# A change to a kernel

A Trainium2 kernel in raw Bass. Each change is traced through the code before it is run; then its result is given, and at the end why.

## The inputs

From the reference program:

~~~python
D_MODEL = 1024
BATCH = 1
SEQ = 256
DEPTH = 1
LRU_WIDTH = 1024
LRU_BLOCKS = 16
LRU_BLOCK_W = LRU_WIDTH // LRU_BLOCKS
CONV_WIDTH = 4
LRU_C = 8.0
HEAD_DIM = 64
N_Q_HEADS = 16
N_KV_HEADS = 4
Q_PER_KV = N_Q_HEADS // N_KV_HEADS
ATTN_WIDTH = N_Q_HEADS * HEAD_DIM
KV_WIDTH = N_KV_HEADS * HEAD_DIM
WINDOW = 128
BLOCK = 128
ROPE_THETA = 10000.0
D_FF = 2816
MACARON_SCALE = 0.5
NORM_EPS = 1e-6
MASK_VALUE = -1e30
IN_WIDTH = 2 * LRU_WIDTH + ATTN_WIDTH + 2 * KV_WIDTH + 2 * D_MODEL
IN_SPLITS = (
    LRU_WIDTH,
    2 * LRU_WIDTH,
    2 * LRU_WIDTH + ATTN_WIDTH,
    2 * LRU_WIDTH + ATTN_WIDTH + KV_WIDTH,
    2 * LRU_WIDTH + ATTN_WIDTH + 2 * KV_WIDTH,
    2 * LRU_WIDTH + ATTN_WIDTH + 2 * KV_WIDTH + D_MODEL,
)
DEPTH_2 = 2
CONV_WIDTH_2 = 512
CONV_GROUPS = 8
CONV_K = 3
MLA_HEADS = 8
MLA_Q_LORA = 256
MLA_KV_LORA = 128
MLA_NOPE = 64
MLA_ROPE = 32
MLA_V = 64
MLA_QK = MLA_NOPE + MLA_ROPE
DIL_PATTERNS = ((128, 1), (512, 4), (2048, 16))
DIL_HEADS = 8
def setup_inputs(seed=0):
    out = dict(first_inputs(seed))
    for name, value in second_inputs(seed + 1).items():
        if name != "x":
            out[name + "_2"] = value
    return out
def setup_inputs(seed=0):
    import zlib
    import numpy as np
    out = dict(_drawn_inputs(seed))
    spreads = {}
    factors = {'lru_b_a': 8.0,
     'lru_b_x': 8.0,
     'attn_sinks': 2.697,
     'ffn2_post_g': 3.133,
     'norm_g_2': 4.304,
     'b_gate_2': 4.319,
     'conv_b_2': 25.754,
     'q_a_norm_g_2': 8.0,
     'kv_a_norm_g_2': 8.0,
     'mla_q_norm_g_2': 8.0,
     'mla_k_norm_g_2': 8.0,
     'dil_q_norm_g_2': 30.447,
     'dil_k_norm_g_2': 30.14}
    for name, (base, spread) in spreads.items():
        noise = np.random.default_rng([zlib.crc32(name.encode()), seed]).standard_normal(out[name].shape)
        drawn = base * np.exp(spread * noise) if base else spread * noise
        out[name] = jnp.asarray(drawn.astype(out[name].dtype))
    for name, factor in factors.items():
        out[name] = (out[name] * factor).astype(out[name].dtype)
    return out
~~~

## The kernel

This version passes the check below. Parts that the changes do not touch are left out, as marked.

~~~python
import math
from contextlib import ExitStack
import concourse.bass as bass
import numpy as np
# ... lines 5 to 10 stand in the diff
P = 128
SEQ = 256
TOK = SEQ // P
D = 1024
KD = D // P
D_FF = 2816
FF_STEP = 256
FF_STEPS = D_FF // FF_STEP
LAYERS = 2
TILE = 1024
RAW = 4
WIDE_RING = 48
BASE_SLOTS = 4
TAIL_SLOTS = 4
ROW = 2048
FFN_TAIL = 12864
BIG = 1e33
NEG = -1e30
# ... lines 29 to 48 left out
FFN_TILES = 6 * FF_STEPS
MIX_CHUNKS = 17
MIX_TILES = 4 * MIX_CHUNKS
FFN1_AT = 0
MIX_AT = FFN1_AT + FFN_TILES
FFN2_AT = MIX_AT + MIX_TILES
LAYER_AT = FFN2_AT + FFN_TILES
# ... lines 56 to 60 left out
def slot_windows():
    wins = [(s, 0, ALL_TILES, 0) for s in range(BASE_SLOTS)]
    for s in range(BASE_SLOTS + 4, BASE_SLOTS + 4 + TAIL_SLOTS):
        wins += [(s, 0, MIX_AT + 8, 0), (s, FFN2_AT, layer_at(0) + 4, MIX_AT + 61)]
    wins += [(4, 0, MIX_AT + 32, 0), (5, 0, MIX_AT + 32, 0), (6, 0, MIX_AT + 32, 0), (7, MIX_AT, MIX_AT + 32, MIX_AT),
             (6, MIX_AT + 56, layer_at(0) + 51, MIX_AT + 52), (7, MIX_AT + 56, FFN2_AT + 4, MIX_AT + 52),
# ... lines 67 to 69 left out
        at, after = layer_at(layer), layer_at(layer + 1)
# ... lines 71 to 89 left out
        before = taken.setdefault(p, [])
# ... lines 91 to 113 left out
def At(base, layer=0, per=0):
    return base + layer * per
class Steps:
    def __init__(self, eng, sem):
        self.eng, self.sem, self.n = eng, sem, 0
# ... lines 119 to 147 left out
def block_program(nc, x, x_feat, weights, consts, params1, gains, lru_w, layer_params, gate_bias, out):
    ctx = ExitStack()
    with ctx:
        def sb(name, shape, dt=F32, align=32):
            return ctx.enter_context(nc.sbuf_tensor(name, shape, dt, align_bytes=align))
        def sem(name):
            return ctx.enter_context(nc.semaphore(name))
# ... lines 155 to 159 left out
        y1_hi = sb("y1_hi", [P, KD, SEQ], F32R, ROW)
        y1_lo = sb("y1_lo", [P, KD, SEQ], F32R, ROW)
# ... lines 162 to 169 left out
        ff_scale = sb("ff_scale", [P, 2 * TOK])
# ... lines 171 to 189 left out
        def view(at, *shape):
            n = int(np.prod(shape))
            assert at + n <= ARENA, (at, shape)
            flat = arena[:, at:at + n]
            if len(shape) == 1:
                return flat
            names = "abcd"[:len(shape)]
            return flat.rearrange(f"p ({' '.join(names)}) -> p {' '.join(names)}",
                                  **{n_: s for n_, s in zip(names[:-1], shape[:-1])})
        XB_W = SEQ + CONV1 - 1
        gain_row = view(1024, D)
        lru_blocks = view(0, 2, KD, P)
        par = view(2048, N_B1)
        half_bias = view(2152, 2 * KD)
        c4 = view(2168, KD)
        soft = view(2176, 6, KD)
        sink_exp = view(2224, TOK * Q_HEADS)
        kv_tok = view(2304, TOK, 512)
        q_t = view(3328, KD, SEQ)
        k_t = view(5376, KV_HEADS // 2, SEQ)
        gate_t = view(5888, 2, TOK, D)
        xb = view(9984, KD, XB_W)
        xc = view(12064, KD, SEQ)
        lru_a = view(14112, KD, SEQ)
        lru_i = view(16160, KD, SEQ)
        lru_e = view(18208, KD, SEQ)
        q_tok = view(14112, TOK, D)
        lru_tl = view(9984, KD, SEQ)
        gelu = norm[:, :, :].rearrange("p t (f s) -> p (t f) s", s=SEQ)
# ... lines 219 to 225 stand in the diff
        dil_k = view(6400, 4 * DIL_GROUPS, SEQ)
        mla_v = view(9472, TOK, 512)
        y_feat = view(10496, 4, SEQ)
        ga_t = view(11520, 3, TOK, D)
        qk = view(11520, TOK, 2 * MLA_HEADS, QK)
        qk_sq = view(14592, TOK, 2 * MLA_HEADS, QK)
        mla_t = view(17664, 2 * MLA_HEADS, SEQ)
        conv_in = view(17664 + 1024, 4, SEQ + CONV2 - 1)
        a_c = view(17664, 4, SEQ)
        a_y = view(17664 + 2056, 4, SEQ)
# ... lines 236 to 242 stand in the diff
            return raw[:, p, :] if p < RAW else (probs, probs_t)[p - RAW][:, :]
        def slot(t):
            s = SLOT_OF[t]
            if s < BASE_SLOTS:
                return w_hi[:, s, :], w_lo[:, s, :]
            if s >= BASE_SLOTS + 4:
                return tail_hi[:, s - BASE_SLOTS - 4, :], tail_lo[:, s - BASE_SLOTS - 4, :]
            hi, lo, f = ((y2_hi, y2_lo, 4), (y2_hi, y2_lo, 0), (y1_hi, y1_lo, 4), (y1_hi, y1_lo, 0))[s - BASE_SLOTS]
            return [v[:, f:f + 4, :].rearrange("p f s -> p (f s)") for v in (hi, lo)]
        psum = ctx.enter_context(nc.psum_tensor("psum", [P, 8, 512], F32))
        def gate_bank(i, tok):
            return (0, 1, 3)[(2 * i + tok) % 3]
        def gate_tile(base, i):
            return base + 6 * i - 2 if i else base
        def first_feat(k):
            at = (k % 4) * SEQ
            return norm[:, k // 4, at:at + SEQ]
        def first_pair(q):
            at = (q % 2) * 2 * SEQ
            return norm[:, q // 2, at:at + 2 * SEQ]
        def sums_of(u):
            qt, heads = UNITS1[u]
            lo = qt * Q_HEADS + min(heads)
# ... lines 266 to 271 stand in the diff
            return psum[:, 2 * (fill % 2):2 * (fill % 2) + 2, :]
        def strided(v):
            return v.rearrange("p (a r) -> p r a", r=STRIDE)
        def grouped(v):
            return v.rearrange("p (r a) -> p r a", r=STRIDE)
        def second_half(fill):
            return pair(fill).rearrange("p b n -> p (b n)")
        def wide(b, n):
            return psum[:, b:8, :].rearrange("p b n -> p (b n)")[:, 0:n]
        HEAD_BANKS = [(6, 0, 0), (7, 4, 0), (6, 0, 1), (7, 4, 1)]
        def head_bank(e):
            bank, f0, tok = HEAD_BANKS[e]
            return (psum[:, bank, :].rearrange("p (f q) -> p f q", q=P),
                    (slice(None), slice(f0, f0 + 4), slice(tok * P, (tok + 1) * P)))
        raw_loaded = [sem(f"raw_loaded{i}") for i in range(RAW + 2)]
        pre_loaded = [sem(f"pre_loaded{i}") for i in range(5)]
        gate_done = sem("gate_done")
# ... lines 289 to 291 left out
        weights_used = sem("weights_used")
# ... lines 293 to 300 left out
        bias_loaded = sem("bias_loaded")
        x_ready = sem("x_ready")
        x_stored = sem("x_stored")
        power_set = sem("power_set")
        mean_ready = sem("mean_ready")
        act_step = sem("act_step")
        dve_step = sem("dve_step")
        squares_ready = sem("squares_ready")
        rstd_ready = sem("rstd_ready")
        idle_operand = sem("idle_operand")
        first_rows_done = sem("first_rows_done")
        norm_turned = sem("norm_turned")
        norm_hi = sem("norm_hi")
        norm_lo = sem("norm_lo")
        post_squares = sem("post_squares")
        post_rstd = sem("post_rstd")
        swish_tanh = sem("swish_tanh")
# ... lines 318 to 323 stand in the diff
        dve_freed = sem("dve_freed")
        scores_ready = sem("scores_ready")
        max_ready = sem("max_ready")
        exp_done = sem("exp_done")
        probs_normed = sem("probs_normed")
        sums_inverted = sem("sums_inverted")
        probs_scaled = sem("probs_scaled")
        probs_turned = sem("probs_turned")
        probs_act = sem("probs_act")
        probs_dve = sem("probs_dve")
        values_ready = sem("values_ready")
        values_read = sem("values_read")
        fold_ready = sem("fold_ready")
        abs_exp = sem("abs_exp")
        rope_ready = sem("rope_ready")
        qk_turned = sem("qk_turned")
        q_copied = sem("q_copied")
# ... lines 341 to 348 left out
        half_swish = sem("half_swish")
# ... lines 350 to 391 left out
         F_GA1, F_PL0, F_PL1, F_PA0, F_PA1) = range(19)
        FILLS2 = "AAA" + "AA" + "AAAAAAA" + "VV" + "AVVV" + "VVVVVV" + "VVVVVV"
        FREED = {"A": act_freed, "V": dve_freed}
        def freed(fill, layer=None):
            fills = FILLS1 if layer is None else FILLS2
            who = fills[fill]
            n = fills[:fill + 1].count(who)
            if layer is None:
                return FREED[who], n
            return FREED[who], At(FILLS1.count(who) + n, layer, FILLS2.count(who))
        def fill_of(chunk):
            return chunk if chunk < 3 else chunk + 2
        def chunk_at(base, chunk):
            return base + (4 * chunk if chunk < 3 else 4 * chunk + 3)
        block = ctx.enter_context(nc.Block())
        @block.sync
        def _(sp):
# ... lines 409 to 414 stand in the diff
                if t == 3:
                    for tok in range(TOK):
                        sp.dma_start(res[:, tok, :], x[tok * P:(tok + 1) * P, :]).then_inc(x_loaded[tok], 16)
            done = TOK * (2 + LAYERS)
            sp.wait_ge(x_ready, done + 1)
            sp.dma_start(out[0:P, :], res[:, 0, :]).then_inc(x_stored, 16)
            for h in range(2):
                part = slice(512 * h, 512 * (h + 1))
                sp.wait_ge(x_ready, done + 2 + h)
                sp.dma_start(out[P:2 * P, part], res[:, 1, part]).then_inc(x_stored, 16)
            sp.wait_ge(x_stored, 16 * 3)
        @block.gpsimd
        def _(pool):
            pool.memset(power[:, :], -0.5).then_inc(power_set, 1)
            pool.wait_ge(power_set, 1)
            jobs = 0
            def inverse_root(at, n, width, done, factor=1.0):
# ... lines 432 to 472 left out
        def _(act):
            step = Steps(act, act_step)
            next_tile = 0
            def split_hi(t):
                if FREE_AT[t]:
                    act.wait_ge(weights_used, FREE_AT[t])
                act.wait_ge(raw_loaded[PLACE[t]], 16 * PLACE_COUNT[t])
                act.activation(slot(t)[0], raw_place(t), ACT.Copy).then_inc(hi_ready, 1)
# ... lines 481 to 494 left out
            def post_square(n, tok, last):
                if tok == 0:
                    act.wait_ge(first_rows_done, n + 1)
                else:
                    act.wait_ge(weights_used, last)
                act.activation(norm[:, tok, :], wide(4 + 2 * tok, D), ACT.Square,
                               accum_out=squares[:, 2 + tok:3 + tok]).then_inc(post_squares, 1)
            def x_copy(n, tok):
                for b in range(2):
                    act.wait_ge(norm_turned, 4 * (n - 1) + 2 * tok + b + 1)
                    act.activation(x_hi[:, 4 * b:4 * b + 4, tok * P:(tok + 1) * P],
                                   psum[:, 4 + 2 * tok + b, :].rearrange("p (k s) -> p k s", s=P), ACT.Copy
                                   ).then_inc(norm_hi, 1)
            def first_copy(q):
                act.wait_ge(feat_loaded[q], 16)
                for k in (2 * q, 2 * q + 1):
                    ins = act.activation(x_hi[:, k, :], first_feat(k), ACT.Copy, scale=first_gain[:, k:k + 1])
                ins.then_inc(norm_hi, 1)
            def load_pre(n):
                act.dma_start(pre_rows[n], gains[2 + n, :, :]).then_inc(pre_loaded[n], 16)
            def bank_copies(dst, f0, src, scale, done):
                for b in range(2):
                    act.activation(dst[:, f0 + 2 * b:f0 + 2 * b + 2, :].rearrange("p f s -> p (f s)"),
                                   src[:, 512 * b:512 * (b + 1)], ACT.Copy, scale=scale).then_inc(done, 1)
            def load_gain(n):
                act.dma_start(gain_row, gains[n, :, :]).then_inc(gain_loaded, 16)
            def load_layer(l):
                act.dma_start(lp, layer_params[l, :, :]).then_inc(layer_loaded, 16)
            def swish(f, i, tok, base):
                if tok == 0:
                    act.wait_ge(gate_done, FF_STEPS * f + i + 1)
                else:
                    act.wait_ge(weights_used, gate_tile(base, i) + 4)
                n = 2 * (FF_STEPS * f + i) + tok
                if i:
                    act.wait_ge(half_swish, n - 1)
                else:
# ... lines 532 to 539 stand in the diff
                               ACT.Copy).then_inc(hidden_hi, 1)
            def block1_scales():
                act.wait_ge(params_loaded, 16)
                act.wait_ge(small_loaded, 16)
                step.link(act.activation(soft[:, 0, :], par[:, B_LAM:B_LAM + KD], ACT.Abs))
                act.activation(soft[:, 1, :], soft[:, 0, :], ACT.Exp, scale=-1.0).then_inc(abs_exp, 1)
            def ffn(f, base):
                if f == 1:
                    swish(1, 0, 0, base)
                    refill(base, 2)
                    x_copy(2, 1)
                    load_gain(2)
                    load_layer(0)
                    load_pre(3)
                    refill(base + 1)
                    refill(base + 2)
                    swish(1, 0, 1, base)
                    refill(base + 4)
                    swish(1, 1, 0, base)
                    refill(base + 5)
                    hidden_copy(1, 0, (0, 1))
# ... lines 561 to 568 stand in the diff
                        refill(base + 1, 1)
                        swish(0, 0, tok, base)
                    refill(base + 2)
                    refill(base + 4, 1)
                    hidden_copy(0, 0, (0, 1))
                    refill(base + 5, 1)
                    refill(base + 6, 1)
# ... lines 576 to 593 stand in the diff
                        act.dma_start(par, params1).then_inc(params_loaded, 16)
                    if f == 0 and i == 3:
                        act.dma_start(cst[:, C_MASK1:], consts[:, C_MASK1:]).then_inc(small_loaded, 16)
                    if f == 0 and i == 5:
                        block1_scales()
                        load_gain(0)
                    if f == 0 and i == 7:
                        load_pre(1)
                i = FF_STEPS - 1
                g = gate_tile(base, i)
                refill(g - 2)
                swish(f, i, 0, base)
                refill(g - 2)
                hidden_copy(f, i, (0,))
                refill(g - 1)
                post_square(2 * f, 0, base + FFN_TILES)
                refill(g)
                refill(g, 1)
# ... lines 612 to 617 left out
                hidden_copy(f, i, (1,))
# ... lines 619 to 631 left out
            def probs_copy(u):
# ... lines 633 to 635 left out
                act.activation(probs_t[:, 0:512], psum[:, 4, :], ACT.Copy).then_inc(probs_act, 1)
            def chunk_done(at):
                act.wait_ge(weights_used, at)
# ... lines 639 to 648 left out
            ffn(0, FFN1_AT)
# ... lines 650 to 654 left out
            act.activation(kv_tok, pair(F_KV), ACT.Copy).then_inc(act_freed, 1)
# ... lines 656 to 659 left out
            def scale_probs(u):
                act.wait_ge(sums_inverted, u - UNITS1_BY_DVE + 1)
                for lo, hi, col in rows1[u]:
                    ins = act.activation(probs[:, lo:hi], probs[:, lo:hi], ACT.Copy, scale=sum_recip[:, col:col + 1])
                ins.then_inc(probs_scaled, 1)
            def heads_copy(e):
                v, part = head_bank(e)
                act.wait_ge(values_ready, (1, 2, 4, 6)[e])
                act.activation(y2_hi[part], v, ACT.Copy).then_inc(heads_hi, 1)
# ... lines 669 to 693 left out
            for c in range(2, MIX_CHUNKS - 2):
                t = At(MIX_AT + 4 * c)
                u = c - 6
                if c == 5:
                    act.wait_ge(qk_turned, 1)
                    act.activation(q_t[:, 0:4, :].rearrange("p a s -> p (a s)"), wide(4, 1024), ACT.Copy,
# ... lines 700 to 702 left out
                if c == 7:
                    chunk_done(t)
                    act.activation(gelu[:, 4:8, :], pair(F_GATE1).rearrange("p b (f s) -> p (b f) s", s=SEQ), ACT.Copy
# ... lines 706 to 710 left out
                if c in (2, 3):
                    h = c - 2
                    act.activation(q_tok[:, :, h * 512:(h + 1) * 512], pair(F_Q0 + h), ACT.Copy).then_inc(act_freed, 1)
                if c in (4, 5):
                    h = c - 4
                    act.activation(xb[:, 4 * h:4 * h + 4, CONV1 - 1:XB_W],
                                   pair(F_XB0 + h).rearrange("p b (f s) -> p (b f) s", s=SEQ), ACT.Copy
# ... lines 718 to 725 left out
                if c == 6:
                    act.activation(gelu[:, 0:4, :], pair(F_GATE0).rearrange("p b (f s) -> p (b f) s", s=SEQ), ACT.Copy
# ... lines 728 to 737 left out
                if c == 5:
                    act.wait_ge(qk_turned, 2)
                    act.activation(k_t.rearrange("p a s -> p (a s)"), psum[:, 4, :], ACT.Copy).then_inc(k_copied, 1)
# ... lines 741 to 785 left out
            post_square(1, 0, FFN2_AT)
# ... lines 787 to 793 left out
            post_square(1, 1, FFN2_AT)
            refill(FFN2_AT, 1)
            refill(FFN2_AT, 1)
            pre_square(2, 1)
            refill(FFN2_AT, 1)
            ffn(1, FFN2_AT)
            step.restart()
            for l in range(LAYERS):
# ... lines 802 to 814 left out
                def dil_evict(j):
# ... lines 816 to 820 left out
                    act.activation(z, pair(fill_of(1 + j)), ACT.Copy).then_inc(act_freed, 1)
# ... lines 822 to 828 left out
                def dil_copy(j):
# ... lines 830 to 840 left out
                    act.activation(dst, turned, ACT.Copy, scale=gain).then_inc(dil_copied, 1)
                for c in range(1, LAYER_CHUNKS + 2):
# ... lines 843 to 850 left out
                    if c == 3:
                        chunk_done(t)
                        up = psum[:, 4:8, :].rearrange("p b (h n) -> p (b h) n", n=P)
                        act.activation(qk[:, :, MLA_HEADS:, 0:NOPE],
                                       up[:, :, 0:NOPE].rearrange("p (t h) n -> p t h n", t=TOK), ACT.Copy
                                       ).then_inc(up_copied, 1)
                        act.activation(mla_v.rearrange("p t (h n) -> p (t h) n", n=HEAD), up[:, :, NOPE:P],
                                       ACT.Copy).then_inc(up_copied, 1)
                    if c != 3 and c < LAYER_CHUNKS + 1:
                        chunk_done(t)
                    if c == 1:
# ... lines 862 to 868 left out
                        act.activation(z[:, :, 0:416], pair(0)[:, :, 0:416], ACT.Copy).then_inc(act_freed, 1)
# ... lines 870 to 877 left out
                    if c == 8:
                        act.activation(dil_v[:, 0, :, :], pair(fill_of(c - 1)), ACT.Copy).then_inc(act_freed, 1)
                    if c in (9, 10):
                        low, high = slice(0, SUB), slice(SUB, P)
                        filled = pair(fill_of(c - 1))
                        act.activation(dil_v[(low, high)[c - 9], 1, :, :], filled[low], ACT.Copy)
                        act.activation(dil_v[(high, low)[c - 9], 2, :, :], filled[high], ACT.Copy
# ... lines 885 to 888 left out
                    if c == 13:
                        act.wait_ge(values_ready, At(UB + 3, l, UNITS_LAYER))
                        act.activation(a_c, pair(fill_of(c - 1)).rearrange("p b (f s) -> p (b f) s", s=SEQ), ACT.Copy
# ... lines 892 to 906 left out
                    if c == 2:
                        act.wait_ge(lora_turned, At(1, l, 1))
                        for k in range(3):
                            gain = lp[:, L_QA + k:L_QA + k + 1]
                            act.activation(y2_hi[:, 4 + k, :], wide(4, 1024)[:, k * SEQ:(k + 1) * SEQ], ACT.Copy,
# ... lines 912 to 917 left out
                    if c == 8:
                        for r in range(2):
                            act.wait_ge(mla_turned, At(r + 1, l, 4))
                            act.activation(mla_t[0:QK, 4 * r:4 * r + 4, :].rearrange("p h s -> p (h s)"),
                                           wide((6, 4)[r % 2], 1024)[0:QK, :], ACT.Copy,
# ... lines 923 to 928 left out
                    if c == 8:
                        for r in range(2, 4):
                            act.wait_ge(mla_turned, At(r + 1, l, 4))
                            act.activation(mla_t[0:QK, 4 * r:4 * r + 4, :].rearrange("p h s -> p (h s)"),
                                           wide((6, 4)[r % 2], 1024)[0:QK, :], ACT.Copy,
                                           scale=lp[0:QK, L_GCOL + r // 2:L_GCOL + r // 2 + 1]
                                           ).then_inc(mla_copied, 1)
                    if c == 2:
# ... lines 937 to 943 left out
                        for tok in range(TOK):
                            act.activation(qk[:, tok, 0:MLA_HEADS, :].rearrange("p h n -> p (h n)"),
                                           wide(2 * ((3 + tok) % 2), MLA_HEADS * QK), ACT.Copy).then_inc(act_freed, 1)
                        refill(t + 6)
                    if c == 14:
                        act.wait_ge(values_read, At(2, l, 4))
                        bank_copies(y1_hi, 4, y_feat.rearrange("p f s -> p (f s)"), 0.5, heads_hi)
                    if c == 17:
                        act.wait_ge(ya_ready, At(1, l, 1))
                        act.activation(y1_hi[:, 0:4, :], a_z, ACT.Copy, scale=0.5).then_inc(ya_hi, 1)
# ... lines 954 to 979 left out
        def _(dve):
            step = Steps(dve, dve_step)
            next_tile = 0
            def split_lo(t):
                hi, lo = slot(t)
                dve.wait_ge(hi_ready, t + 1)
                dve.tensor_tensor(lo, raw_place(t), hi.bitcast(F32), ALU.subtract).then_inc(lo_ready, 1)
# ... lines 987 to 992 left out
            def rest(out_, in_, scale, hi):
                return dve.scalar_tensor_tensor(out_, in_, scale, hi.bitcast(F32), ALU.mult, ALU.subtract)
# ... lines 995 to 1016 left out
                                         ALU.mult, ALU.mult).then_inc(pre_scaled, 1)
            def x_rest(n, tok):
                for b in range(2):
                    part = (slice(None), slice(4 * b, 4 * b + 4), slice(tok * P, (tok + 1) * P))
                    dve.wait_ge(norm_hi, norm_count(n, tok, b))
                    dve.tensor_tensor(x_lo[part], psum[:, 4 + 2 * tok + b, :].rearrange("p (k s) -> p k s", s=P),
                                      x_hi[part].bitcast(F32), ALU.subtract).then_inc(norm_lo, 1)
            def first_rest(q):
                dve.wait_ge(norm_hi, norm_count(0, 0, q))
                for k in (2 * q, 2 * q + 1):
                    ins = rest(x_lo[:, k, :], first_feat(k), first_gain[:, k:k + 1], x_hi[:, k, :])
                ins.then_inc(norm_lo, 1)
            def swish_scales(f, tok):
                dve.wait_ge(rstd_ready, 2 * TOK * f + tok + 1)
                root = rstd[:, tok:tok + 1]
                dve.tensor_scalar(ff_scale[:, tok:tok + 1], root, 0.5, None, ALU.mult).then_inc(scale_ready, 1)
                dve.scalar_tensor_tensor(ff_scale[:, TOK + tok:TOK + tok + 1], root, 0.5, root, ALU.mult, ALU.mult
                                         ).then_inc(scale_ready, 1)
# ... lines 1035 to 1051 stand in the diff
                h = 2 * (i % 2)
                dve.tensor_tensor(y1_lo[:, h:h + 2, cols],
                                  psum[:, 2, :].rearrange("p (a s) -> p a s", s=SEQ)[:, :, cols],
                                  y1_hi[:, h:h + 2, cols].bitcast(F32), ALU.subtract).then_inc(hidden_lo, 1)
            def ffn(f, base):
                if f == 1:
                    swiglu(1, 0, (0,))
                    x_rest(2, 1)
                    swish_scales(1, 1)
                    refill(base, 2)
                    refill(base, 2)
                    refill(base + 1)
                    refill(base + 2)
                    swiglu(1, 0, (1,))
                    refill(base + 4)
                    swiglu(1, 1, (0,))
                    refill(base + 5)
                    hidden_rest(1, 0, (0, 1))
                    refill(base + 6)
# ... lines 1071 to 1077 stand in the diff
                        refill(base + 1, 1)
                        swiglu(0, 0, (tok,))
                    refill(base + 2)
                    refill(base + 4, 1)
                    hidden_rest(0, 0, (0, 1))
                    refill(base + 5, 1)
                    refill(base + 6, 1)
# ... lines 1085 to 1100 stand in the diff
                        block1_constants(i - 5)
                i = FF_STEPS - 1
                g = gate_tile(base, i)
                refill(g - 2)
                swiglu(f, i, (0,))
                refill(g - 2)
                hidden_rest(f, i, (0,))
                refill(g - 1)
                post_scale(2 * f, 0)
                post_add(2 * f, 0)
                refill(g)
                refill(g, 1)
                refill(g, 1)
                pre_scale(2 * f + 1, 0)
                swiglu(f, i, (1,))
                refill(g + 2, 1)
                x_rest(2 * f + 1, 0)
                hidden_rest(f, i, (1,))
# ... lines 1119 to 1136 left out
            def probs_copy(u, blocks):
                dve.wait_ge(probs_turned, u)
                if u == 4:
                    dve.tensor_copy(probs_t[:, 0:512], psum[:, 4, :]).then_inc(probs_act, 1)
                n = (blocks - 4) * P
                dve.tensor_copy(probs_t[:, 512:512 + n], psum[:, 5, 0:n]).then_inc(probs_dve, 1)
            def recip_sums(lo, hi):
                step.link(dve.reciprocal(sum_recip[:, lo:hi], scores_sum[:, lo:hi]))
            def rotate(first, second, cos, sin, temps):
# ... lines 1146 to 1151 left out
                step.mark(dve.tensor_tensor(first, tmp[0], tmp[1], ALU.subtract))
# ... lines 1153 to 1181 left out
            ffn(0, FFN1_AT)
# ... lines 1183 to 1219 left out
            def heads_rest(e):
                v, part = head_bank(e)
                dve.wait_ge(heads_hi, e + 1)
                ins = dve.tensor_tensor(y2_lo[part], v, y2_hi[part].bitcast(F32), ALU.subtract)
# ... lines 1224 to 1237 left out
            def lru_scan(half):
# ... lines 1239 to 1246 left out
                step.link(dve.tensor_scalar(flat(y1_hi[:, fs, :]), flat(gelu[:, fs, :]), 0.5, None, ALU.mult))
                rest(y1_lo[:, fs, :], gelu[:, fs, :], 0.5, y1_hi[:, fs, :]).then_inc(lru_lo, 1)
# ... lines 1249 to 1272 left out
            def gated_lru(h, at):
                dve.wait_ge(weights_used, at)
                gated(merged1[:, :, h * 512:(h + 1) * 512], gate_t[:, 0, :, h * 512:(h + 1) * 512], F_PL0 + h
                      ).then_inc(dve_freed, 1)
            def add_product1(h):
                part = slice(h * 512, (h + 1) * 512)
                dve.wait_ge(weights_used, MIX_AT + 4 * (14 + h))
# ... lines 1280 to 1378 left out
            refill(FFN2_AT, 1)
            ffn(1, FFN2_AT)
            step.restart()
            for l in range(LAYERS):
# ... lines 1383 to 1419 left out
                def gate_heads(u, qt, gate, residues=1):
# ... lines 1421 to 1423 left out
                    return dve.tensor_tensor(y, psum[:, 6 + qt, :].rearrange("p (f r a) -> p f r a", f=4, r=residues),
# ... lines 1425 to 1452 left out
                for c in range(1, LAYER_CHUNKS + 2):
# ... lines 1454 to 1462 left out
                    if c == 14:
                        dve.wait_ge(weights_used, t)
# ... lines 1465 to 1469 left out
                    if c == 15:
                        conv2((1, 2))
                        dve.wait_ge(weights_used, t)
# ... lines 1473 to 1483 left out
                    if 17 <= c <= 22:
# ... lines 1485 to 1487 left out
                        dve.wait_ge(weights_used, t)
# ... lines 1489 to 1493 left out
                    if c == 23:
                        dve.wait_ge(weights_used, t)
# ... lines 1496 to 1547 left out
                    if c in (22, 23):
                        dve.wait_ge(weights_used, (t + 2))
# ... lines 1550 to 1586 left out
                    if c == 14:
                        bank_rests(y1_lo, y1_hi, 4, y_feat.rearrange("p f s -> p (f s)"), 0.5, heads_hi, At(4, l, 4),
# ... lines 1589 to 1592 left out
                    if c == 17:
                        dve.wait_ge(ya_hi, At(1, l, 1))
                        rest(y1_lo[:, 0:4, :], a_z, 0.5, y1_hi[:, 0:4, :]).then_inc(ya_lo, 1)
                t = chunk_at(base, LAYER_CHUNKS + 2)
                dve.wait_ge(weights_used, t)
                add_product(1, 1)
                refill(t, 1)
                dve.wait_ge(weights_used, t + 2)
# ... lines 1601 to 1605 left out
                dve.wait_ge(weights_used, t + 4)
# ... lines 1607 to 1613 left out
                if l + 1 < LAYERS:
# ... lines 1615 to 1619 left out
                    dve.wait_ge(weights_used, t + 12)
# ... lines 1621 to 1625 left out
                else:
                    for h in range(2):
                        part = slice(512 * h, 512 * (h + 1))
                        dve.wait_ge(weights_used, t + (10, 12)[h])
                        dve.tensor_tensor(res[:, 1, part], res[:, 1, part], psum[:, 6 + h, :], ALU.add
# ... lines 1631 to 1633 left out
        def _(pe):
# ... lines 1635 to 1657 left out
            def dense(t, xs, ks, width, out_of, first, last):
# ... lines 1659 to 1661 left out
                ins.then_inc(weights_used, 1)
            def one_half(t, tok, xs, ks, width, out_of, first, last):
# ... lines 1664 to 1666 left out
                if tok:
                    ins.then_inc(weights_used, 1)
                return ins
            def dense_features(t, q, out_):
# ... lines 1671 to 1682 left out
                ins.then_inc(weights_used, 1)
            def dense_strided(t, q, out_):
# ... lines 1685 to 1689 left out
                ins.then_inc(weights_used, 1)
            def turn(out_, in_):
                return pe.transpose(out_, in_, ident)
            def turn_norm(n, tok):
                pe.wait_ge(pre_scaled, TOK * (n - 1) + tok + 1)
                for k in range(KD):
                    ins = turn(psum[:, 4 + 2 * tok + k // 4, (k % 4) * P:(k % 4 + 1) * P],
# ... lines 1697 to 1702 left out
                                q == 0, q == 3)
            def gate(f, i, tok, q):
                ins = norm_product(2 * f, gate_tile(At(FFN1_AT, f, FFN2_AT - FFN1_AT), i) + q, tok, q,
                                   psum[:, gate_bank(i, tok), :])
                if tok == 0 and q == 3:
                    ins.then_inc(gate_done, 1)
            def down(f, i, tok, j):
                last = i == FF_STEPS - 1
                if j == 0:
                    pe.wait_ge(hidden_lo, hidden_count(f, i, (tok,) if last else (0, 1)))
                h = 2 * (i % 2)
                t = At(FFN1_AT, f, FFN2_AT - FFN1_AT) + (FFN_TILES - 2 if last else 6 * i + 8) + j
                ins = one_half(t, tok, (y1_hi[:, h:, :], y1_lo[:, h:, :]), (j,), D,
                               lambda tok_, n0, n1: wide(4 + 2 * tok_, D)[:, n0:n1], i == 0 and j == 0, last and j == 1)
                if last and tok == 0 and j == 1:
                    ins.then_inc(first_rows_done, 1)
            def turn_hidden(f, i, toks):
                for tok in toks:
# ... lines 1721 to 1727 stand in the diff
                if f == 0:
                    for q in range(4):
                        for tok in both:
                            gate(0, 0, tok, q)
                    pe.wait_ge(ident_loaded, 16)
                    for q in range(4):
                        for tok in both:
                            if q == 0 and tok == 1:
                                pe.wait_ge(hidden_ready, 1)
                            gate(0, 1, tok, q)
                        if q == 1:
                            turn_hidden(0, 0, both)
                else:
                    for q in range(4):
                        gate(1, 0, 0, q)
                    gate(1, 1, 0, 0)
                    turn_norm(2, 1)
                    gate(1, 1, 0, 1)
                    gate(1, 1, 0, 2)
                    for q in range(4):
                        gate(1, 0, 1, q)
                    gate(1, 1, 0, 3)
                    pe.wait_ge(hidden_ready, TOK * FF_STEPS + 1)
                    for q in range(4):
# ... lines 1752 to 1771 stand in the diff
                        gate(f, i, tok, q)
                for j in range(2):
                    down(f, i - 1, 0, j)
                turn_hidden(f, i, both)
                i = FF_STEPS - 1
                for q in range(4):
                    gate(f, i, 0, q)
                for j in range(2):
                    down(f, i - 1, 0, j)
                turn_hidden(f, i, (0,))
                down(f, i - 2, 1, 0)
                for j in range(2):
                    down(f, i, 0, j)
                down(f, i - 2, 1, 1)
                for q in range(4):
                    gate(f, i, 1, q)
                down(f, i - 1, 1, 0)
                turn_norm(2 * f + 1, 0)
                down(f, i - 1, 1, 1)
                turn_hidden(f, i, (1,))
                first_piece()
                for j in range(2):
                    down(f, i, 1, j)
# ... lines 1795 to 1817 left out
            def warm(n):
                for _ in range(n):
                    pe.matmul(psum[:, 0, 0:SEQ], gate_t[:, 0, 0, 0:P], gate_t[:, 0, 0, 0:SEQ], start=True, stop=True)
# ... lines 1821 to 1834 left out
            def values1(u):
# ... lines 1836 to 1841 left out
                for s in range(qt + 1):
                    for i in range(2):
                        first = (i * (qt + 1) + s) * n
                        ins = pe.matmul(psum[i * HEAD:(i + 1) * HEAD, bank, at:at + n], v_cols(min(heads) + i, s),
                                        probs_t[:, first:first + n], start=s == 0, stop=s == qt)
                ins.then_inc(values_ready, 1)
            def out_products(t, turn_second, n, following):
                def out_of(h):
                    return lambda tok, n0, n1: psum[:, 4 + 2 * tok + h, :]
# ... lines 1851 to 1890 left out
            for c in range(2, MIX_CHUNKS - 1):
# ... lines 1892 to 1908 left out
                for q in range(4):
# ... lines 1910 to 1913 left out
                    if c in (11, 12):
                        h, k = PAIRED[4 * (c - 11) + q]
                        pe.wait_ge(lru_lo, k // 2 + 1)
                        dense(t + q, (y1_hi, y1_lo), (2 * k, 2 * k + 1), 512,
# ... lines 1918 to 1935 left out
                    if c == 5 and q == 1:
                        pe.wait_ge(q_copied, 1)
                        for j in range(2):
                            for tok in range(TOK):
                                ins = turn(psum[:, 4, j * SEQ + tok * P:j * SEQ + (tok + 1) * P],
# ... lines 1941 to 1955 left out
            for l in range(LAYERS):
# ... lines 1957 to 2005 left out
                def head_pair(h, qt, blocks, first):
                    out_ = psum[:, 6 + qt, (h // 2) * P:(h // 2 + 1) * P]
# ... lines 2008 to 2014 left out
                def dil_pair(h, qt, places):
                    out_ = psum[:, 6 + qt, (h // 2) * P:(h // 2 + 1) * P]
# ... lines 2017 to 2051 left out
                for c in range(2, LAYER_CHUNKS):
# ... lines 2053 to 2094 left out
                    if c == 2:
                        pe.wait_ge(*freed(1, l))
                        for tok in range(TOK):
                            if tok:
                                pe.wait_ge(*freed(2, l))
                            for k in range(2):
# ... lines 2101 to 2106 left out
                                if tok:
                                    ins.then_inc(weights_used, 1)
# ... lines 2109 to 2120 left out
                for m in range(3):
                    t = chunk_at(base, LAYER_CHUNKS + m)
                    xs = ((y1_hi, y1_lo), (y1_hi[:, 4:, :], y1_lo[:, 4:, :]), (y2_hi, y2_lo))[m]
# ... lines 2124 to 2139 left out
def weight_tiles(named):
# ... lines 2141 to 2153 left out
    def ffn(w_gu, w_down):
        def gate_up(i):
            a = i * FF_STEP
            chunk(np.concatenate([w_gu[:, a:a + FF_STEP], w_gu[:, D_FF + a:D_FF + a + FF_STEP]], 1), 0)
        def down(i):
            chunk(w_down[i * FF_STEP:(i + 1) * FF_STEP], 0, D, 1)
        gate_up(0)
        for i in range(1, FF_STEPS):
            gate_up(i)
            down(i - 1)
        down(FF_STEPS - 1)
# ... lines 2165 to 2273 left out
~~~

## The check

Each version is built for the chip and then run in the instruction-level simulator with its race detector on. The run must end, and the outputs must be finite and agree with the reference within bounds. A version can fail by a data race, a semaphore race, a deadlock, NaN or inf, wrong values, a read of memory that it has not written, or a refusal by the build. The simulator fills memory that was never written with NaN and refuses most reads of bytes that still belong to an earlier tile.

## Change 1, to the kernel above

~~~diff
--- before.py
+++ after.py
@@ -5,6 +5,7 @@
 from concourse import mybir
 F32 = mybir.dt.float32
 F32R = mybir.dt.float32r
+U16 = mybir.dt.uint16
 ALU = mybir.AluOpType
 ACT = mybir.ActivationFunctionType
 AX = mybir.AxisListType
@@ -219,7 +220,7 @@
         merged1 = view(18208, TOK, D)
         merge_tmp1 = view(14112, TOK, 512)
         ff_t = view(9984, TOK, FF_STEP)
-        ff_a = view(9984 + 512, TOK, FF_STEP)
+        ff_a = view(9984 + 512, 2, TOK, P)
         lp = view(0, N_LP)
         dil_v = view(256, DIL_GROUPS, TOK, 512)
         dil_q = view(3328, 4 * DIL_GROUPS, SEQ)
@@ -236,7 +237,10 @@
         a_z = view(17664, 4, SEQ)
         merged2 = view(17664, TOK, D)
         merge_tmp2 = view(17664 + 2048, TOK, 512)
-        ff_b = view(11008, TOK, FF_STEP)
+        ff_b = view(11008, 2, TOK, P)
+        ff_planes = view(7168, 2 * FF_STEP).bitcast(U16)
+        ff_swapped = view(7680, 2 * FF_STEP).bitcast(U16)
+        ff_joined = view(8192, 2, SEQ)
         pre_rows = [None, view(3328, D), view(2304, D), view(5888, D), view(9472, D)]
         def raw_place(t):
             p = PLACE[t]
@@ -266,6 +270,16 @@
             return lo, lo + len(heads)
         def norm_count(n, tok, b):
             return 4 * n + 2 * tok + b + 1 if n else b + 1
+        def by_transfer(i):
+            return 1 <= i < FF_STEPS - 2
+        def packed_count(f, i):
+            return (FF_STEPS - 3) * f + i
+        def turned_count(f, i, toks):
+            return 4 * f + (1 if i == 0 else i - FF_STEPS + 4) + (toks[0] if len(toks) == 1 else 0)
+        def swap_before(f, i):
+            ahead = (13 if i == 1 else 14) if f == 0 and i < 4 else 17
+            return At(FFN1_AT, f, FFN2_AT - FFN1_AT) + 6 * i - 2 + ahead
+        SWAPS = {swap_before(f, i): packed_count(f, i) for f in range(2) for i in range(1, FF_STEPS - 2)}
         def hidden_count(f, i, toks):
             return (FF_STEPS + 1) * f + i + 1 + (toks[0] if len(toks) == 1 else 0)
         def pair(fill):
@@ -318,6 +332,9 @@
         scale_ready = sem("scale_ready")
         hidden_ready = sem("hidden_ready")
         hidden_turned = sem("hidden_turned")
+        hidden_packed = sem("hidden_packed")
+        hidden_swapped = sem("hidden_swapped")
+        hidden_joined = sem("hidden_joined")
         hidden_hi = sem("hidden_hi")
         hidden_lo = sem("hidden_lo")
         act_freed = sem("act_freed")
@@ -409,6 +426,10 @@
             for t in range(ALL_TILES):
                 if t < KD // 2:
                     sp.dma_start(first_pair(t), x_feat[t, :, :]).then_inc(feat_loaded[t], 16)
+                if t in SWAPS:
+                    sp.wait_ge(hidden_packed, SWAPS[t])
+                    sp.dma_start_transpose(ff_swapped.rearrange("p (b s) -> p b s", s=P), ff_planes
+                                           ).then_inc(hidden_swapped, 16)
                 if PLACE_LAST[t] is not None:
                     sp.wait_ge(lo_ready, PLACE_LAST[t] + 1)
                 sp.dma_start(raw_place(t), weights[t, :, :]).then_inc(raw_loaded[PLACE[t]], 16)
@@ -532,8 +553,24 @@
                     act.wait_ge(scale_ready, 2 * (TOK * f + tok) + 1)
                 act.activation(ff_t[:, tok, :], psum[:, gate_bank(i, tok), 0:FF_STEP], ACT.Tanh,
                                scale=ff_scale[:, tok:tok + 1]).then_inc(swish_tanh, 1)
+            def hidden_pack(f, i):
+                act.wait_ge(hidden_ready, TOK * (FF_STEPS * f + i) + TOK)
+                ff = (ff_a, ff_b)[i % 2].rearrange("p a b c -> p (a b c)").bitcast(U16)
+                act.activation(ff_planes.rearrange("p (h n) -> p h n", h=2), ff.rearrange("p (n h) -> p h n", h=2),
+                               ACT.Copy).then_inc(hidden_packed, 1)
+            def hidden_join(f, i):
+                act.wait_ge(hidden_swapped, 16 * packed_count(f, i))
+                act.wait_ge(hidden_lo, hidden_count(f, i - 1, (0, 1)))
+                act.activation(ff_joined.rearrange("p a b -> p (a b)").bitcast(U16).rearrange("p (n h) -> p h n", h=2),
+                               ff_swapped.rearrange("p (h n) -> p h n", h=2), ACT.Copy).then_inc(hidden_joined, 1)
+            def joined_copy(f, i):
+                act.wait_ge(hidden_joined, packed_count(f, i))
+                if i > 1:
+                    act.wait_ge(weights_used, At(FFN1_AT, f, FFN2_AT - FFN1_AT) + 6 * i - 2)
+                h = 2 * (i % 2)
+                act.activation(y1_hi[:, h:h + 2, :], ff_joined, ACT.Copy).then_inc(hidden_hi, 1)
             def hidden_copy(f, i, toks):
-                act.wait_ge(hidden_turned, hidden_count(f, i, toks))
+                act.wait_ge(hidden_turned, turned_count(f, i, toks))
                 cols = slice(toks[0] * P, (toks[-1] + 1) * P)
                 h = 2 * (i % 2)
                 act.activation(y1_hi[:, h:h + 2, cols], psum[:, 2, :].rearrange("p (a s) -> p a s", s=SEQ)[:, :, cols],
@@ -561,8 +598,8 @@
                     refill(base + 6)
                     refill(base + 7)
                     swish(1, 1, 1, base)
+                    hidden_pack(1, 1)
                     refill(base + 8)
-                    hidden_copy(1, 1, (0, 1))
                     refill(base + 9)
                 else:
                     for tok in range(TOK):
@@ -576,18 +613,25 @@
                     for tok in range(TOK):
                         swish(0, 1, tok, base)
                     refill(base + 7, 1)
+                    hidden_pack(0, 1)
                     refill(base + 8, 1)
-                    hidden_copy(0, 1, (0, 1))
                     refill(base + 9, 1)
                 for i in range(2, FF_STEPS - 1):
                     g = gate_tile(base, i)
                     most = 1 if f == 0 and i < 4 else 2
                     for j in range(4):
                         refill(g + j, most)
+                        if j == 1:
+                            hidden_join(f, i - 1)
+                        if j == 2:
+                            joined_copy(f, i - 1)
                     for tok in range(TOK):
                         swish(f, i, tok, base)
                     refill(g + 4, most)
-                    hidden_copy(f, i, (0, 1))
+                    if by_transfer(i):
+                        hidden_pack(f, i)
+                    else:
+                        hidden_copy(f, i, (0, 1))
                     if i < FF_STEPS - 2:
                         refill(g + 5, most)
                     if f == 0 and i == 2:
@@ -1035,17 +1079,25 @@
             def swiglu(f, i, toks):
                 ff = (ff_a, ff_b)[i % 2]
                 n = TOK * (FF_STEPS * f + i)
+                def halves(v):
+                    return v.rearrange("p (j s) -> p j s", s=P)
                 for tok in toks:
                     dve.wait_ge(swish_tanh, n + tok + 1)
-                    dve.scalar_tensor_tensor(ff[:, tok, :], ff_t[:, tok, :], 1.0, psum[:, gate_bank(i, tok), 0:FF_STEP],
+                    dve.scalar_tensor_tensor(ff[:, :, tok, :], halves(ff_t[:, tok, :]), 1.0,
+                                             halves(psum[:, gate_bank(i, tok), 0:FF_STEP]),
                                              ALU.add, ALU.mult).then_inc(half_swish, 1)
                 for tok in toks:
                     dve.wait_ge(half_swish, n + tok + 1)
                     if i == 0:
                         dve.wait_ge(scale_ready, 2 * (TOK * f + tok) + 2)
-                    dve.scalar_tensor_tensor(ff[:, tok, :], ff[:, tok, :], ff_scale[:, TOK + tok:TOK + tok + 1],
-                                             psum[:, gate_bank(i, tok), FF_STEP:2 * FF_STEP], ALU.mult, ALU.mult
-                                             ).then_inc(hidden_ready, 1)
+                    dve.scalar_tensor_tensor(ff[:, :, tok, :], ff[:, :, tok, :], ff_scale[:, TOK + tok:TOK + tok + 1],
+                                             halves(psum[:, gate_bank(i, tok), FF_STEP:2 * FF_STEP]),
+                                             ALU.mult, ALU.mult).then_inc(hidden_ready, 1)
+            def joined_rest(f, i):
+                dve.wait_ge(hidden_hi, hidden_count(f, i, (0, 1)))
+                h = 2 * (i % 2)
+                dve.tensor_tensor(y1_lo[:, h:h + 2, :], ff_joined, y1_hi[:, h:h + 2, :].bitcast(F32), ALU.subtract
+                                  ).then_inc(hidden_lo, 1)
             def hidden_rest(f, i, toks):
                 dve.wait_ge(hidden_hi, hidden_count(f, i, toks))
                 cols = slice(toks[0] * P, (toks[-1] + 1) * P)
@@ -1071,7 +1123,6 @@
                     refill(base + 7)
                     swiglu(1, 1, (1,))
                     refill(base + 8)
-                    hidden_rest(1, 1, (0, 1))
                     refill(base + 9)
                 else:
                     for tok in range(TOK):
@@ -1085,16 +1136,18 @@
                     swiglu(0, 1, (0, 1))
                     refill(base + 7, 1)
                     refill(base + 8, 1)
-                    hidden_rest(0, 1, (0, 1))
                     refill(base + 9, 1)
                 for i in range(2, FF_STEPS - 1):
                     g = gate_tile(base, i)
                     most = 1 if f == 0 and i < 4 else 2
                     for j in range(4):
                         refill(g + j, most)
+                        if j == 2:
+                            joined_rest(f, i - 1)
                     swiglu(f, i, (0, 1))
                     refill(g + 4, most)
-                    hidden_rest(f, i, (0, 1))
+                    if not by_transfer(i):
+                        hidden_rest(f, i, (0, 1))
                     if i < FF_STEPS - 2:
                         refill(g + 5, most)
                     if f == 0 and i in (5, 6):
@@ -1721,7 +1774,7 @@
                     pe.wait_ge(hidden_ready, TOK * (FF_STEPS * f + i) + tok + 1)
                     for j in range(2):
                         ins = turn(psum[:, 2, j * SEQ + tok * P:j * SEQ + (tok + 1) * P],
-                                   (ff_a, ff_b)[i % 2][:, tok, j * P:(j + 1) * P])
+                                   (ff_a, ff_b)[i % 2][:, j, tok, :])
                 ins.then_inc(hidden_turned, 1)
             def ffn(f, first_piece):
                 both = (0, 1)
@@ -1752,20 +1805,16 @@
                         gate(1, 1, 1, q)
                         if q == 1:
                             turn_hidden(1, 0, both)
-                for tok in both:
-                    down(f, 0, tok, 0)
-                turn_hidden(f, 1, both)
-                for tok in both:
-                    down(f, 0, tok, 1)
+                for j in range(2):
+                    for tok in both:
+                        down(f, 0, tok, j)
                 for i in range(2, FF_STEPS - 2):
                     for q in range(4):
                         for tok in both:
                             gate(f, i, tok, q)
-                    for tok in both:
-                        down(f, i - 1, tok, 0)
-                    turn_hidden(f, i, both)
-                    for tok in both:
-                        down(f, i - 1, tok, 1)
+                    for j in range(2):
+                        for tok in both:
+                            down(f, i - 1, tok, j)
                 i = FF_STEPS - 2
                 for q in range(4):
                     for tok in both:
~~~

### Trace

1. The diff, hunk by hunk.
- `U16` dtype added.
- `ff_a`, `ff_b` keep 512 words each but become `[P, 2, TOK, P]`. New arena views are `ff_planes` at 7168, `ff_swapped` at 7680 and `ff_joined` at 8192, 512 words each.
- Helpers `by_transfer`, `packed_count`, `turned_count`, `swap_before`, `SWAPS`.
- Semaphores `hidden_packed`, `hidden_swapped`, `hidden_joined`.
- SP: a transposing DMA placed in the weight stream, behind a wait on `hidden_packed`.
- ScalarE: `hidden_pack`, `hidden_join`, `joined_copy`; `hidden_copy` now waits on `turned_count`; call sites changed.
- VectorE: `swiglu` writes the new layout; `joined_rest` replaces `hidden_rest` for chunks 1..8.
- TensorE: `turn_hidden` indexes the new layout; its calls for chunks 1..8 are removed; the `down` products are regrouped.

2. Layout. `ff` holds (j, tok, c), 512 words, so 1024 u16 values; `hidden_pack` makes two planes (h, n) with n = j*256 + tok*128 + c. The transpose sees eight blocks of 128 columns, b = 4h + 2j + tok, and puts column c on partition c with the token along s. `hidden_join` interleaves h back, so word n = j*256 + tok*128 + s, which is `ff_joined[c, j, token]`. u16 through ScalarE's fp32 is exact below 65536. Values agree with what the PE turn gave. The elements are two bytes wide, the issuer is SP, and the destination is SBUF with 128 partitions: the Trainium skill's DMA page asks for HWDGE, an SBUF destination and two-byte elements. It names only bf16 and fp16, so u16 rests on the width.

3. Arena overlap. The new views cover 7168..8704, inside `gate_t` (5888..9984). `warm` reads only 5888..6144. `pre_rows[3]`, loaded in FFN2, covers 5888..6912; `pre_rows[1]` and `[2]` end at 4352 and 3328. `dil_k` (6400..9472) belongs to the layers after FFN2. No printed FFN access meets the new views.

4. Counts. `hidden_turned` now rises for chunk 0, chunk 9, and chunk 10 twice: 4 per FFN. `turned_count(0,0)`=1, `(0,9)`=2, `(0,10,(0,))`=3, `(0,10,(1,))`=4; f=1 adds 4. `packed_count(1,1)`=9, after 8 packs. `hidden_hi` and `hidden_lo` still rise 12 times per FFN. Counts agree.

5. Reuse of the three staging buffers. Could pack(i) overwrite planes still being transposed? ScalarE passes `hidden_join(f, i-1)`, which waits `hidden_swapped >= 16*packed_count`, before pack(i): closed. Could transpose(i) overwrite `ff_swapped` under join(i-1)? `joined_copy` waits for `hidden_joined` before pack(i), and SP waits for `hidden_packed`: closed. `ff_joined` is rewritten only after `act.wait_ge(hidden_lo, hidden_count(f, i - 1, (0, 1)))`: closed.

6. `y1_hi` reuse. `joined_copy(f,i)` writes the half that down(i-2) read; those tiles are 6i-4 and 6i-3, and the wait is for 6i-2 uses. Closed. `ff_a`/`ff_b`: swiglu(i) overwrites what pack(i-2) read; join(i-2) waited for that transpose before swish(i) was issued. Closed.

7. Does SP's wait close a cycle? For f=0, i>=4, the swap stands before tile g+17, with g=6i-2. The windows give 11 slots (0..3, 8..11, 4, 5, 6), so by `refill(g + 4)` the furthest tile is about g+15 if `refill` goes by freed slots. Early on, the swap for i=1 stands before tile 17. ScalarE makes seven refill calls before that pack, six of them single; if each took a tile, a starting fill of 11 would reach tile 17 and stop there. The starting fill and `refill` are left out, so this stays open. The spacing 17, 24, 30 does match the 7 and 6 single refills between packs.

8. Waits that went with the removed turns. `turn_hidden` contains `pe.wait_ge(hidden_ready, TOK * (FF_STEPS * f + i) + tok + 1)`. It is gone for chunks 1..8. What else did that wait protect? `gate_bank` is `(0, 1, 3)[(2 * i + tok) % 3]`: three banks in rotation, so use u = 2i+tok takes the bank of u-3.

9. First trip, f=0, i=2. gate(2, tok 0): u=4, bank 1, last used by u=1 (chunk 0, tok 1). `turn_hidden(0, 0, both)` waited `hidden_ready >= 2`: closed. gate(2, tok 1): u=5, bank 3, last used by u=2, chunk 1 tok 0. Its readers are `swish(0, 1, 0)` on ScalarE and both instructions of `swiglu` on VectorE, the last raising `hidden_ready` to 3. Before the change, turn_hidden(0, 1, both) waited for 3 and 4 ahead of gate(2). After it, TensorE runs the gates of chunk 1, down(0), then the gates of chunk 2.

10. Does down(0) order it? It waits `hidden_lo` for chunk 0. VectorE issues `hidden_rest(0, 0, (0, 1))` before `swiglu(0, 1, (0, 1))`, so that count arrives without chunk 1's reads. No order.

11. Middle trip, i=5. gate(5, tok 1): u=11, bank 3, last u=8, chunk 4 tok 0. The wait ahead of it is in down(3), on `hidden_lo` of chunk 3. That comes from `joined_rest(f, 3)`, issued at j == 2 of trip 4, ahead of `swiglu(f, 4, (0, 1))`. Unordered again. Last trip, i=9: gate(9, tok 1) is u=19, bank 1, last u=16, chunk 8 tok 0; the same holds.

12. Could the weight wait order it? Gate tiles for i=5 are 28..31. VectorE splits ahead of use: with 11 slots, refills before swiglu(4) reach about tile 36, so `lo_ready` for tile 28 need not follow swiglu(4). Could left-out `norm_product` hold a `hidden_ready` wait? It receives only `2 * f`, a tile, tok, q and the bank; the code guards the bank explicitly elsewhere, with `pe.wait_ge(hidden_ready, 1)` for u=3 and `TOK * FF_STEPS + 1` in FFN2. `gate` has no wait of its own. Nothing printed replaces the removed one.

13. Consequence. TensorE's start of a new accumulation in the bank is unordered with VectorE's reads of it through `psum[:, gate_bank(i, tok), ...]`. The Trainium skill's PSUM page says that the hardware does not arbitrate between engines on one bank and quadrant, and requires a semaphore guard. Down products taking longer than the activation would be timing, not an order.

14. Weighing. Layout, counts and the new staging buffers hold. The early swap might deadlock, but that rests on left-out lines. The dropped `hidden_ready` wait leaves a PSUM write-after-read with no order from chunk 2 tok 1 onwards, on every trip. Forecast: a data race on a gate bank.

Verdict before the run: it fails with a data race (chance of passing: 9 in 100).

### Result

The version failed with a data race.

~~~text
PsumBankConflict: PSUM bank conflict (core 0): PE WRITE(psum) and the earlier Activation READ(psum) both use PSUM bank 3, partitions 0-31, and nothing orders them: the earlier instruction is Activation instruction #28 and engine PE is only synchronized with Activation instructions through #27.
Prior Instruction I-1174 : ACT Activation wait:S[half_swish]>=1 out=[dt.float32@arena_set+9984:[[21760, 128], [1, 256]]] in=[dt.float32@psum_set+1536:[[4096, 128], [1, 256]], 0, dt.float32@ff_scale_set:[[4, 128], [1, 1]], 0] func=ActivationFunctionType.Tanh  update:S[swish_tanh]++1
Current Instruction I-5554 :  PE Matmult wait:S[norm_lo]>=1 out=[dt.float32@psum_set+1536:[[4096, 128], [1, 512]]] in=[dt.float32r@tail_hi_49_set+3072:[[4096, 128], [1, 512]], dt.float32r@x_hi_set+128:[[2048, 128], [1, 128]]] start_tensor_calc=True stop_tensor_calc=False tile_size=(128, 128) tile_position=(0, 0) 
~~~

## Trying a fix

Steps 8 to 11 found this fault. The message's bank 3 is use u=5, `gate(0, 2, 1, 0)`; Activation #28 is the tanh of `swish(0, 1, 0)`, use u=2. The removed `turn_hidden` wait ordered them. A wait inside `gate` serves chunks 2 to 9 in both loops.

~~~diff
--- before.py
+++ after.py
@@ -1756,4 +1756,6 @@
                                 q == 0, q == 3)
             def gate(f, i, tok, q):
+                if tok == 1 and q == 0 and 1 < i < FF_STEPS - 1:
+                    pe.wait_ge(hidden_ready, TOK * (FF_STEPS * f + i - 1) + 1)
                 ins = norm_product(2 * f, gate_tile(At(FFN1_AT, f, FFN2_AT - FFN1_AT), i) + q, tok, q,
                                    psum[:, gate_bank(i, tok), :])
~~~

`hidden_ready` at that count follows the tanh and both `swiglu` reads of chunk i-1, token half 0. Token half 0 of chunk i needs nothing: `down` of chunk i-2 already follows that chunk's pack or turn. The `swiglu` waited for needs only gates issued earlier, so the wait should add no cycle. The hidden risk is the swap's place in SP's weight stream, which could still deadlock on left-out refill lines. Passing is likelier than not. Chance of passing: 77 in 100.

The patched version passed the check.

The run confirms that the added wait clears the bank conflict and that the swaps still end without deadlock; it was not run on a chip. From chunk 3 on, the `swiglu` waited for needs more than gates: `joined_rest` of chunk i-2 stands before it on VectorE and needs SP's transpose of that chunk; the run shows no deadlock from this. The wait cures the fault for chunks 2 to 9 of FFN1 and chunks 3 to 9 of FFN2. For chunk 2 of FFN2 the wait is redundant. It also holds back the gates of token half 0 at q = 1 to 3, which stand behind it in TensorE's queue and do not need it.

## Why change 1 failed

A new accumulation in a PSUM bank and quadrant has to be ordered against every other engine's reads there: after the reads of what it overwrites, and before or after the others, never beside them. The Trainium skill's PSUM page says that the hardware does not arbitrate one bank and quadrant; on a chip an overlap raises an error and mostly gives the reader wrong data. Before the change, the transposes of chunk i-1 supplied that order as a side effect of waiting for their operand.

The trace in hindsight. Steps 8 to 10 decided it. Step 13 speaks only of "VectorE's reads", though the reader in the message is ScalarE and step 9 had listed its `swish(0, 1, 0)`.

Step 14's "on every trip" is too wide: in FFN2 VectorE issues `swiglu(1, 1, (0,))` before `hidden_rest(1, 0, (0, 1))`, so the `hidden_lo` wait in `down(f, 0, tok, j)` already orders chunk 1 token 0's reads before the gates of chunk 2 there.

Steps 7 and 12 leaned on left-out `refill` and slot lines and on a guess about `norm_product`; the message settles that nothing there orders this pair. The patched version leaves the swaps as they are, so step 7's possible deadlock did not occur in the simulator. The u16 transpose of step 2 passed there too, which does not settle the chip.

To carry over. When a change removes a consumer from an engine's queue, list what its semaphore wait also protected: here a transpose's wait was the only order between the readers of bank 3 for chunk 1 token 0 in FFN1 and the next matmul reusing the bank.
